# A change to a kernel

A Trainium2 kernel in raw Bass. Each change is traced through the code before it is run; then its result is given, and at the end why.

## The inputs

From the reference program:

~~~python
D_MODEL = 1024
BATCH = 1
SEQ = 256
DEPTH = 1
EPS = 1e-5
HYENA_WIDTH = D_MODEL // 2
SHORT_CONV = 3
FILTER_EMB_DIM = 17
FILTER_BANDS = (FILTER_EMB_DIM - 1) // 2
FILTER_HIDDEN = 64
DECAY_TARGET = 1e-2
FAST_DECAY_PCT = 0.3
SLOW_DECAY_PCT = 1.5
ATTN_HEADS = 4
ATTN_HEAD_DIM = 64
ATTN_V_DIM = 2 * ATTN_HEAD_DIM
ATTN_WIDTH = ATTN_HEADS * ATTN_V_DIM
Q_BLOCK = 128
N_BRANCHES = 2
IN_COLS = 3 * HYENA_WIDTH + 3 * ATTN_WIDTH + N_BRANCHES * D_MODEL
N_EXPERTS = 32
TOP_K = 4
D_EXPERT = D_MODEL
SWIGLU_LIMIT = 7.0
SWIGLU_ALPHA = 1.702
EXPERT_BLOCK = 256
kernel_name = "hybrid_hyena_diffattn_moe_adaln"
~~~

The reference program's inputs, by name, type and shape:

~~~text
x: float32 [1, 256, 1024]
c: float32 [1, 1024]
w_ada: float32 [1, 1024, 6144]
b_ada: float32 [1, 6144]
norm_mix_g: float32 [1, 1024]
w_in: float32 [1, 1024, 5120]
b_in: float32 [1, 5120]
hy_conv_w: float32 [1, 3, 1536]
hy_conv_b: float32 [1, 1536]
filt_w1: float32 [1, 17, 64]
filt_b1: float32 [1, 64]
filt_w2: float32 [1, 64, 64]
filt_b2: float32 [1, 64]
filt_w3: float32 [1, 64, 64]
filt_b3: float32 [1, 64]
filt_w4: float32 [1, 64, 1024]
filt_freq: float32 [1, 64]
hy_d_skip: float32 [1, 512]
lambda_qk: float32 [1, 4, 64]
attn_subln_g: float32 [1, 128]
w_hy_out: float32 [1, 512, 1024]
w_attn_out: float32 [1, 512, 1024]
w_mix_out: float32 [1, 1024, 1024]
norm_ffn_g: float32 [1, 1024]
w_router: float32 [1, 1024, 32]
b_router: float32 [1, 32]
w_gate_up: float32 [1, 32, 1024, 2048]
b_gate_up: float32 [1, 32, 2048]
w_down: float32 [1, 32, 1024, 1024]
b_down: float32 [1, 32, 1024]
final_norm_g: float32 [1024]
~~~

## The kernel

This version passes the check below. Parts that the changes do not touch are left out, as marked.

~~~python
import math
from contextlib import ExitStack
import concourse.bass as bass
from concourse import mybir
F32 = mybir.dt.float32
I32 = mybir.dt.int32
U32 = mybir.dt.uint32
ALU = mybir.AluOpType
ACT = mybir.ActivationFunctionType
AX = mybir.AxisListType
P = 128
D = 1024
L = 256
TT = L // P
KD = D // P
HW = 512
CT = HW // P
HEADS = 4
E = 32
TOPK = 4
FE = 1024
SLOTS = 64
ITEMS = 48
EXTRA = ITEMS - E
EPS = 1e-5
LAM_INIT = 0.2
SLOPES = [2.0 ** (-8.0 * (h + 1) / HEADS) for h in range(HEADS)]
TWO_PI = 2.0 * math.pi
TAB = {}
# ... lines 30 to 34 left out
TABW = _at
# ... lines 36 to 70 left out
def build(nc, a, out):
    with ExitStack() as ctx:
        regions = {}
        top = [0]
        def region(name, words):
            regions[name] = (top[0], words)
            top[0] += words
        for name, words in (
                ("ring", 24576), ("dft", 1024), ("inv", 1024), ("qm", 2048), ("ur", 12 * 258), ("uc", 3072),
                ("kf", 2560), ("x", 2048), ("adr", 1536), ("on", 512), ("xn", 2048), ("ht", 2048),
                ("kt", 1024), ("ve", 1024), ("sc", 1024), ("at", 512), ("ab", 512),
                ("g1b", 1024), ("g2b", 1024), ("gub", 1024),
                ("tab", TABW), ("prm", 128), ("prmT", 128), ("lam", 256), ("bv", 512), ("br", 32),
                ("cs", 256), ("mask", 128), ("modc", 48), ("tiny", 1040)):
            region(name, words)
        arena = ctx.enter_context(nc.sbuf_tensor("arena", [P, top[0]], F32))
        table_i = ctx.enter_context(nc.sbuf_tensor("table_i", [1, 64], I32))
        ps = ctx.enter_context(nc.psum_tensor("ps", [P, 8, 512], F32))
        def at(name, off=0, words=None):
            o, w = regions[name]
            words = w - off if words is None else words
            assert off + words <= w, name
            return arena[:, o + off:o + off + words]
        def tab(name):
            o, w = TAB[name]
            return at("tab", o, w)
        def span(name, off, words):
            o = regions[name][0] + off
            return arena[:, o:o + words]
# ... lines 100 to 102 left out
        NJ, NC = 4, 2
# ... lines 104 to 110 left out
        Y = at("ur", 0, 2048).rearrange("p (f c) -> p f c", f=4)
# ... lines 112 to 138 left out
        cs = at("cs").rearrange("p (k r) -> p k r", k=KD)
        wr = at("lam").rearrange("p (k e) -> p k e", k=KD)
        wr_scaled = at("cs").rearrange("p (k e) -> p k e", k=KD)
        modc = at("modc").rearrange("p (g q j) -> p g q j", g=3, q=4)
# ... lines 143 to 147 left out
        tiny_at = [0]
        def tiny(words):
            o = tiny_at[0]
            tiny_at[0] += words
            return at("tiny", o, words)
        ss, rs, ss4 = tiny(2), tiny(2), tiny(4)
# ... lines 154 to 166 left out
        M = tiny(64).rearrange("p (t e) -> p t e", t=TT)
        G = tiny(64).rearrange("p (t e) -> p t e", t=TT)
# ... lines 169 to 181 left out
        GT = oh_words
        hTp = at("ht", 0, 1024).rearrange("p (k s) -> p k s", k=KD)
        Sel = at("ht", 1024, 256).rearrange("p (t s) -> p t s", t=TT)
        Wt = at("ht", 1280, 256).rearrange("p (t s) -> p t s", t=TT)
        Wtmp = at("ht", 1536, 256).rearrange("p (t s) -> p t s", t=TT)
        Pw = at("ht", 1792, 256).rearrange("p (t q) -> p t q", t=TT)
        actT = tab("dist").rearrange("p (j s) -> p j s", j=4)
        u_sb, s_sb, g_sb = at("kf", 2024, 512), at("g1b", 0, 512), at("g1b", 512, 512)
        t_sb = act_o = u_sb
        mask = at("mask").rearrange("p (i s) -> p i s", i=2)
        fin = at("xn").rearrange("p (t d) -> p t d", t=TT)
        zT = at("sc", 0, 256)
        w1, w2, w3 = at("sc", 256, 64), at("sc", 320, 64), at("sc", 384, 64)
        hid = at("qm", 0, 256)
        ang, turns = at("kt", 0, 256), at("kt", 256, 256)
        C_C, C_BHY, C_BQ, C_BK, C_BG, C_W, C_CB, C_DS, C_SG, C_F = 0, 8, 20, 24, 28, 44, 80, 92, 96, 97
        def col(c, p0=0, p1=P):
            return prmT[p0:p1, c:c + 1]
        def sem(name):
            return ctx.enter_context(nc.semaphore(name))
        names = """tab_in x_in prm_in filt_in decay_in dft_in inv_in ada_in lam_in bv_in br_in wr_in gain_in
# ... lines 203 to 207 left out
            u_ps u_sb v_sb vT_rdy vt_ps vt_sb V_ps Y_rdy yT_ps yhy_rdy lam_a lam_e
            s_ps s_sb negm_rdy exp_done a_rdy aT_ps aT_sb o_ps o_sq on_rdy oT_ps oT_sb
            rb_ps rb_sb pj_ps pj_sb gat_rdy mix_ps x1_rdy x2_rdy x1_sq  x1T_ps bc_sb x1T_dve x1T_act exc_sb
            log_ps top_rdy top_exp m_rdy rank_ps cnt_ps cnt_sb ex_ps g_all gt_ps gt_sb tables sel0_rdy m01_rdy ga0_act ga0_dve
            consumed tr_done sc_done ga_done pt_done
            g_rdy sig_rdy act_rdy actT_rdy y_rdy ga_sb pt_sb sel_rdy wt_rdy mask_rdy
            sc_tile fin_sq fin_rdy dve_step act_step dve_loop pool_step""".split()
        S = {n: sem(n) for n in names}
        s_front = [sem(f"front_in{j}") for j in range(6)]
        s_slot = [sem(f"slot_in{k}") for k in range(11)]
        s_last = [sem(f"last_down_in{c}") for c in range(4)]
        pj_bank = (0, 1, 4, 5)
        class Steps:
            def __init__(self, eng, s, base=0):
                self.eng, self.s, self.base, self.n = eng, s, base, 0
            def __call__(self, ins):
                ins.then_inc(self.s, 1)
                self.n += 1
                self.eng.wait_ge(self.s, self.base + self.n)
            def start(self, ins):
                ins.then_inc(self.s, 1)
                self.n += 1
        def sig(eng, ins, name, value):
            ins.then_inc(S[name], 1)
            eng.wait_ge(S[name], value)
# ... lines 233 to 253 left out
        def block_view(b):
            kind = b[0]
            k = {"ada": 2, "in": 8, "hy": 4, "att": 4, "mix": 4}[kind]
            return ring[where[b] % 6].rearrange("p (k n) -> p k n", k=k)
        w_gu, w_dn = a["w_gate_up"], a["w_down"]
        in8, in9, hy, att, mix0, mix1 = (ring[where[b] % 6] for b in blocks[-6:])
        slots = [in8, span("dft", 0, 4096), in9, hy, att, span("ur", 4096, 4096), span("kt", 0, 4096), mix0, mix1,
                 span("ur", 0, 4096), span("x", 0, 4096)]
        NS = len(slots)
        A0, DA, B0, DB, PAIR = 0, NJ, NJ + NC, 2 * NJ + NC, 2 * (NJ + NC)
        FIXED = E // 2 - 1
        fixed_slot = [(PAIR * FIXED + i) % NS for i in range(DB)]
        uses_before = [sum(n % NS == k for n in range(PAIR * FIXED)) for k in range(NS)]
        def place(p, i):
            if isinstance(p, int):
                n = PAIR * p + i
                return slots[n % NS], s_slot[n % NS], 16 * (n // NS + 1)
            k = fixed_slot[i]
            return slots[k], s_slot[k], p * 16 + 16 * (uses_before[k] + 1 - FIXED)
        def piece(c):
            return slots[fixed_slot[DA + c // 2]][:, 2048 * (c % 2):2048 * (c % 2 + 1)]
        def used(p, i):
            return p * PAIR + i
        fgB = slots[fixed_slot[A0]][:, 0:D]
        junk = slots[fixed_slot[A0 + 1]][:, 0:2048]
        block = ctx.enter_context(nc.Block())
        @block.sync
        def _(sp):
            def wait_used(b):
                kind, i, j = b
                if kind == "ada":
# ... lines 285 to 302 left out
            for n, b in enumerate(blocks):
# ... lines 304 to 308 left out
                elif n == 2:
                    sp.dma_start(dft, a["t_dft"].rearrange("(t p) f -> p t f", p=P)).then_inc(S["dft_in"], 16)
            def gate_up(place_, expert, j):
                dst, landed, _ = place_
                src = w_gu[expert, j] if isinstance(expert, int) else w_gu[bass.ds(expert, 1), j]\
                    .rearrange("o p n -> p (o n)")
                sp.dma_start(dst, src).then_inc(landed, 16)
            def down(place_, expert, c):
                dst, landed, _ = place_
                src = w_dn[expert, c] if isinstance(expert, int) else w_dn[bass.ds(expert, 1), c]\
                    .rearrange("o p n -> p (o n)")
                sp.dma_start(dst, src).then_inc(landed, 16)
            wait_used(blocks[-6])
            gate_up(place(0, 0), 0, 0)
# ... lines 323 to 340 left out
            down(place(0, DB), 1, 0)
            def free(p, i):
                sp.wait_ge(S["consumed"], used(p, i - NS + 1))
            def pair_of(p, e_a, e_b):
                for j in range(NJ):
                    free(p, A0 + j)
                    gate_up(place(p, A0 + j), e_a, j)
                for c in range(NC):
                    if isinstance(p, int):
                        free(p, DA + c)
                    else:
                        sp.wait_ge(S["consumed"], used(p, c - 1))
                    down(place(p, DA + c), e_a, c)
                for j in range(NJ):
                    free(p, B0 + j)
                    gate_up(place(p, B0 + j), e_b, j)
                if isinstance(p, int):
                    for c in range(NC):
                        free(p, DB + c)
                        down(place(p, DB + c), e_b, c)
                else:
                    for c in range(4):
                        sp.wait_ge(S["consumed"], used(p, DA + c // 2 + 1))
                        sp.dma_start(piece(c), w_dn[bass.ds(e_b, 1), c // 2, :, 2048 * (c % 2):2048 * (c % 2 + 1)]
                                     .rearrange("o p n -> p (o n)")).then_inc(s_last[c], 16)
            def expert_of(index):
                return sp.value_load(table_i[0:1, bass.ds(index, 1)], min_val=0, max_val=E - 1)
            free(0, DB + 1)
            down(place(0, DB + 1), 1, 1)
            for p in range(1, FIXED):
                pair_of(p, 2 * p, 2 * p + 1)
            sp.wait_ge(S["tables"], 2)
            n_pairs = sp.value_load(table_i[0:1, 48:49], min_val=E // 2, max_val=ITEMS // 2)
            with sp.Fori(FIXED, n_pairs) as p:
                pair_of(p, expert_of(p * 2), expert_of(p * 2 + 1))
            q = sp.value_load(table_i[0:1, 49:50], min_val=E // 2 - 1, max_val=ITEMS // 2 - 1)
            sp.wait_ge(S["consumed"], used(q, DA))
            sp.dma_start(fgB, a["final_norm_g"][:].partition_broadcast(P)).then_inc(S["fg_in"], 16)
            for t in range(TT):
                for h in range(2):
                    sp.wait_ge(S["fin_rdy"], 2 * t + h + 1)
                    sp.dma_start(out[0, t * P:(t + 1) * P, 512 * h:512 * (h + 1)], fin[:, t, 512 * h:512 * (h + 1)])\
                        .then_inc(S["out_done"], 16)
            sp.wait_ge(S["out_done"], 16 * TT * 2)
        @block.gpsimd
        def _(pool):
            nc.gpsimd.memset(prm, 0.0).then_inc(S["prm_zero"], 1)
            pool.wait_ge(S["filt_sb"], TT)
            pool.wait_ge(S["kB_ps"], 2)
            nc.gpsimd.memset(uraw[:, :, 0:1], 0.0).then_inc(S["pad_zero"], 1)
            nc.gpsimd.memset(uraw[:, :, 257:258], 0.0).then_inc(S["pad_zero"], 1)
        @block.tensor
        def _(pe):
            mm = pe.matmul
            def bank(b, n=512, o=0):
                return ps[:, b, o:o + n]
            def front_in(b):
                n = where[b]
                pe.wait_ge(s_front[n % 6], 16 * (n // 6 + 1))
                return block_view(b)
# ... lines 401 to 403 left out
            pe.wait_ge(S["filt_in"], 16 * 5)
            mm(ps[0:64, 0, 0:256], w1[0:17, :], zT[0:17, :], start=True, stop=True).then_inc(S["f1_ps"], 1)
            pe.wait_ge(S["hid_1"], 1)
            mm(ps[0:64, 1, 0:256], w2[0:64, :], hid[0:64, :], start=True, stop=True).then_inc(S["f2_ps"], 1)
            pe.wait_ge(S["hid_2"], 1)
            mm(ps[0:64, 2, 0:256], w3[0:64, :], hid[0:64, :], start=True, stop=True).then_inc(S["f3_ps"], 1)
            def ada_first(b, js):
                for j in js:
# ... lines 412 to 425 left out
            def ada_cols(g, b):
                for j in range(4):
                    last = pe.transpose(bank(b, 128, j * 128), adr[g][:, j * P:(j + 1) * P], ident)
                return last
# ... lines 430 to 439 left out
            for s in range(2):
                for t in range(TT):
                    mm(bank(4 + 2 * s + t), hid[0:64, t * P:(t + 1) * P], w4[0:64, s * HW:(s + 1) * HW],
                       start=True, stop=True).then_inc(S["f4_ps"], 1)
            ada_first(3, (1,))
            pe.wait_ge(S["xn_rdy"], 1)
# ... lines 446 to 614 left out
            def mixed(t, c0, n, k):
                return mm(bank(7 if c0 == 768 else 2 * t + c0 // 512, n), merged[:, k, t * P:(t + 1) * P],
                          mix[k // 4][:, k % 4, c0:c0 + n], start=(k == 0), stop=(k == KD - 1), skip_group_check=True)
# ... lines 618 to 665 left out
            def add_x1(t, h):
                mm(bank(2 * t + h), ident, x1[:, t, h * 512:(h + 1) * 512], start=True, stop=False, skip_group_check=True)
# ... lines 668 to 677 left out
            pe.wait_ge(S["gub_in"], 32)
            pe.wait_ge(S["mask_rdy"], 1)
            biases(0)
            add_x1(1, 0)
# ... lines 682 to 698 left out
            def expert_sums():
                pe.wait_ge(S["cnt_sb"], 2)
                mm(bank(1, 48, 384), cntT2[0:E, :], tri[0:E, 0:48], start=True, stop=True).then_inc(S["ex_ps"], 1)
            def gather(p):
                pe.wait_ge(S["sel_rdy"], p + 1)
                for half in range(2):
                    b = 7 - half
                    if half and isinstance(p, int) and p == 1:
                        pe.wait_ge(S["gt_sb"], 1)
                    for kk in range(4):
                        k = 4 * half + kk
                        for t in range(TT):
                            last = mm(bank(b, 128, kk * 128), xn[:, t, k * P:(k + 1) * P], Sel[:, t, :],
                                      start=(t == 0), stop=(t == TT - 1))
                    last.then_inc(S["ga_done"], 1)
            def gate_up_block(p, s, j):
                w, landed, count = place(p, (B0 if s else A0) + j)
                pe.wait_ge(landed, count)
                for kk in range(2):
                    k = 2 * j + kk
                    for b in range(2):
                        for h in range(2):
                            o = kk * 2048 + b * 1024 + h * 512
                            last = mm(ps[64 * h:64 * h + 64, 4 + b, :], hTp[:, k, s * 64:(s + 1) * 64],
                                      w[:, o:o + 512], start=False, stop=(k == KD - 1))
                last.then_inc(S["consumed"], 1)
            def gate_up(p, s):
                biases(s)
                for j in range(NJ):
                    gate_up_block(p, s, j)
            def act_transpose():
                for j in range(4):
                    last = pe.transpose(bank(7, 128, j * 128), act_o[:, j * P:(j + 1) * P], ident)
                last.then_inc(S["tr_done"], 1)
            def down(pieces):
                n = KD // len(pieces)
                for c, (rows, landed, count) in enumerate(pieces):
                    pe.wait_ge(landed, count)
                    for qq in range(n):
                        q = n * c + qq
                        lhs = actT[:, q % 4, (q // 4) * 64:(q // 4) * 64 + 64]
                        for h in range(2):
                            last = mm(ps[64 * h:64 * h + 64, 6, :], lhs,
                                      rows[:, qq * D + h * 512:qq * D + (h + 1) * 512],
                                      start=(q == 0), stop=(q == 7))
                    if q % 4 == 3:
                        last.then_inc(S["consumed"], 1)
            def scatter(stop):
                for t in range(TT):
                    for h in range(2):
                        last = mm(bank(2 * t + h), Pw[:, t, :], y[:, h * 512:(h + 1) * 512],
                                  start=False, stop=stop, skip_group_check=True)
                    if stop and t < TT - 1:
                        last.then_inc(S["sc_tile"], 1)
                last.then_inc(S["sc_done"], 1)
            def place_weights():
                for t in range(TT):
                    last = pe.transpose(bank(7, 128, t * 128), Wt[:, t, :], ident)
                last.then_inc(S["pt_done"], 1)
            pe.wait_ge(S["sel0_rdy"], 1)
            gather0(0, 0)
            gather0(0, 1)
            pe.wait_ge(S["sel_rdy"], 1)
            gather0(1, 0).then_inc(S["ga_done"], 1)
            gather0(1, 1).then_inc(S["ga_done"], 1)
            for j in range(NJ):
                if j % 2:
# ... lines 766 to 769 left out
                if j < 2:
                    gather0(0, j + 2)
                    gather0(1, j + 2).then_inc(S["ga_done"], 1)
                if j == 0:
                    counts()
# ... lines 775 to 783 left out
            def down_bias():
                pe.wait_ge(S["gt_sb"], 1)
                pe.wait_ge(S["bd_sb"], 1)
                for t in range(TT):
                    for h in range(2):
                        mm(bank(2 * t + h), GT[64:64 + E, t * P:(t + 1) * P], b_down[64:64 + E, h * 512:(h + 1) * 512],
                           start=False, stop=False, skip_group_check=True)
            def down_a(p):
                pe.wait_ge(S["act_rdy"], p * 2 + 1)
                act_transpose()
                pe.wait_ge(S["actT_rdy"], p * 2 + 1)
                down([place(p, DA + c) for c in range(NC)])
            def gate_up_b(p):
                gate_up(p, 1)
                pe.wait_ge(S["y_rdy"], p * 2 + 1)
                if isinstance(p, int) and p == 0:
                    expert_weights_turned()
                gather(p + 1)
            def down_b(p):
                pe.wait_ge(S["ga_sb"], p * 2 + 1)
                pe.wait_ge(S["act_rdy"], p * 2 + 2)
                act_transpose()
                pe.wait_ge(S["actT_rdy"], p * 2 + 2)
                pe.wait_ge(S["wt_rdy"], p + 1)
                place_weights()
                pe.wait_ge(S["ga_sb"], p * 2 + 2)
                if isinstance(p, int):
                    down([place(p, DB + c) for c in range(NC)])
                else:
                    down([(piece(c), s_last[c], p * 16 + 16 * (1 - FIXED)) for c in range(4)])
            down_a(0)
            gate_up_b(0)
            down_b(0)
            def pair_of(p):
                pe.wait_ge(S["mask_rdy"], p + 1)
                gate_up(p, 0)
                pe.wait_ge(S["y_rdy"], p * 2)
                pe.wait_ge(S["pt_sb"], p)
                scatter(False)
                down_a(p)
                gate_up_b(p)
                down_b(p)
            for p in range(1, FIXED):
                pair_of(p)
            down_bias()
            pe.wait_ge(S["tables"], 2)
            n_pairs = pe.value_load(table_i[0:1, 48:49], min_val=E // 2, max_val=ITEMS // 2)
            with pe.Fori(FIXED, n_pairs) as p:
                pair_of(p)
            pe.wait_ge(S["y_rdy"], n_pairs * 2)
            pe.wait_ge(S["pt_sb"], n_pairs)
            scatter(True)
        @block.scalar
        def _(act):
            A = nc.scalar.activation
            step = Steps(act, S["act_step"])
            for dst, name in ((zT[0:17, :], a["t_z"]), (w1[0:17, :], a["filt_w1"][0]), (w2[0:64, :], a["filt_w2"][0]),
                              (w3[0:64, :], a["filt_w3"][0]), (w4[0:64, :], a["filt_w4"][0])):
                act.dma_start(dst, name).then_inc(S["filt_in"], 16)
            act.dma_start(x, a["x"][0].rearrange("(t p) d -> p t d", p=P)).then_inc(S["x_in"], 16)
            for q in range(4):
# ... lines 845 to 859 left out
            def sine(n):
                act.wait_ge(S[f"ang_{n}"], 1)
                A(hid[0:64, :], ang[0:64, :], ACT.Sin).then_inc(S[f"hid_{n}"], 1)
# ... lines 863 to 865 left out
            for t in range(TT):
                A(xn[:, t, :], x[:, t, :], ACT.Square, accum_out=ss[:, t:t + 1]).then_inc(S["x_sq"], 1)
            bias_rows(1)
            bias_rows(2)
# ... lines 870 to 950 left out
            def row_squares(t, h, ready):
# ... lines 952 to 954 left out
                A(squares, x1[:, t, 512 * h:512 * (h + 1)], ACT.Square,
                  accum_out=ss4[:, 2 * t + h:2 * t + h + 1]).then_inc(S["x1_sq"], 1)
            def columns_in(t, half):
                act.wait_ge(S["x1T_ps"], 1 + t + half * t)
                A(hT[:, 4 * half:4 * half + 4, t * P:(t + 1) * P],
                  ps[:, 5, :].rearrange("p (k t) -> p k t", k=4), ACT.Copy).then_inc(S["x1T_act"], 1)
            row_squares(0, 0, 1)
            row_squares(0, 1, 2)
# ... lines 963 to 966 left out
            for n in range(2):
                act.wait_ge(S["ga_done"], 2 * n + 1)
                for c in range(2):
                    k = 4 * n + c
                    last = A(hTp[:, k, :], ps[:, 7, (2 * n + c) * P:(2 * n + c + 1) * P], ACT.Identity, scale=gs2(k), bias=sh2(k))
                last.then_inc(S["ga0_act"], 1)
            act.wait_ge(S["top_rdy"], 1)
            A(gexp, gexp, ACT.Exp).then_inc(S["top_exp"], 1)
            def sigmoid(i):
                act.wait_ge(S["g_rdy"], i + 1)
                A(s_sb, g_sb, ACT.Sigmoid, scale=1.702).then_inc(S["sig_rdy"], 1)
            def act_copy(i):
                act.wait_ge(S["tr_done"], i + 1)
                A(actT.rearrange("p j s -> p (j s)"), ps[:, 7, :], ACT.Copy).then_inc(S["actT_rdy"], 1)
            def gathered_half(p, half):
                act.wait_ge(S["ga_done"], p * 2 + (half + 3))
                for kk in range(4):
                    k = 4 * half + kk
                    last = A(hTp[:, k, :], ps[:, 7 - half, kk * P:(kk + 1) * P], ACT.Identity,
                             scale=gs2(k), bias=sh2(k))
                last.then_inc(S["ga_sb"], 1)
            def gathered(p):
                for half in range(2):
                    gathered_half(p, half)
            def pair_of(p):
                sigmoid(p * 2)
                act_copy(p * 2)
                sigmoid(p * 2 + 1)
                if isinstance(p, int) and p == 0:
                    act.wait_ge(S["gt_ps"], 1)
                    A(GT[64:64 + E, :], ps[0:E, 6, 0:256], ACT.Copy).then_inc(S["gt_sb"], 1)
                gathered(p + 1)
                act_copy(p * 2 + 1)
            pair_of(0)
            act.wait_ge(S["tables"], 2)
            n_pairs = act.value_load(table_i[0:1, 48:49], min_val=E // 2, max_val=ITEMS // 2)
            with act.Fori(1, n_pairs) as p:
                pair_of(p)
            for t in range(TT):
                if t < TT - 1:
                    act.wait_ge(S["sc_tile"], t + 1)
                else:
                    act.wait_ge(S["sc_done"], n_pairs)
                for h in range(2):
                    A(junk[:, 512 * (2 * t + h):512 * (2 * t + h + 1)], ps[:, 2 * t + h, :], ACT.Square,
                      accum_out=ss4[:, 2 * t + h:2 * t + h + 1]).then_inc(S["fin_sq"], 1)
        @block.vector
        def _(v):
            V = nc.vector
            step = Steps(v, S["dve_step"])
            def rstd1(dst, src, n, done=None):
                m, t = nwt[:, 0:1], nwt[:, 4:5]
                step(V.tensor_scalar(m, src, -0.5 / n, -0.5 * EPS, ALU.mult, ALU.add))
                step(V.tensor_scalar(dst.bitcast(I32), m.bitcast(I32), -0.5, float(0x5F3759DF - 1077936128), ALU.mult, ALU.add))
                for n in range(3):
                    step(V.scalar_tensor_tensor(t, dst, m, dst, ALU.mult, ALU.mult))
                    last = V.scalar_tensor_tensor(dst, t, 1.5, dst, ALU.add, ALU.mult)
                    if n < 2 or done is None:
                        step(last)
                if done is not None:
                    last.then_inc(done, 1)
            def rstd_start(dst, src, n):
                w = dst.shape[1]
                m = nwt[:, 0:w]
                step(V.tensor_scalar(m, src, 1.0 / n, EPS, ALU.mult, ALU.add))
                step(V.tensor_scalar(dst.bitcast(I32), m.bitcast(I32), -0.5, float(0x5F3759DF), ALU.mult, ALU.add))
            def rstd_round(dst, done=None):
                w = dst.shape[1]
                m, t = nwt[:, 0:w], nwt[:, 4:4 + w]
# ... lines 1036 to 1040 left out
                else:
                    last.then_inc(done, 1)
            def rstd(dst, src, n, done=None):
                rstd_start(dst, src, n)
                rstd_round(dst)
                rstd_round(dst)
                rstd_round(dst, done)
# ... lines 1048 to 1065 left out
            step(V.tensor_tensor(cb, at("cs", 0, 8), prmT[:, C_C:C_C + 8], ALU.mult))
# ... lines 1067 to 1194 left out
            def head_squares(t):
                v.wait_ge(S["o_sq"], t + 1)
                step(V.tensor_reduce(oss, at("bv").rearrange("p (h e) -> p h e", h=HEADS), AX.X, ALU.add))
# ... lines 1198 to 1252 left out
            def rows_of(p):
                src = ohI[:, bass.ds(p * 2, 2)] if not isinstance(p, int) else ohI[:, 2 * p:2 * p + 2]
                V.tensor_copy(mask, src.unsqueeze(2).to_broadcast([P, 2, SLOTS])).then_inc(S["mask_rdy"], 1)
# ... lines 1256 to 1313 left out
            columns_gathered(0)
            def blocks_beyond(dst, cnt, tmp, signal=None):
                step(V.tensor_scalar(dst, cnt, 64.0, None, ALU.is_gt))
                for n, edge in enumerate((128.0, 192.0)):
# ... lines 1318 to 1325 left out
            def positions():
# ... lines 1327 to 1336 left out
                step(V.tensor_reduce(pk, pos_k, AX.X, ALU.add))
            def activate(i, done, st):
                v.wait_ge(S["consumed"], done)
                sig(v, V.tensor_scalar(g_sb, ps[:, 4, :], 7.0, None, ALU.min), "g_rdy", i + 1)
                st(V.tensor_scalar(u_sb, ps[:, 5, :], 7.0, -7.0, ALU.min, ALU.max))
                st(V.scalar_tensor_tensor(t_sb, u_sb, 1.0, g_sb, ALU.add, ALU.mult))
                v.wait_ge(S["sig_rdy"], i + 1)
                V.tensor_tensor(act_o, t_sb, s_sb, ALU.mult).then_inc(S["act_rdy"], 1)
            def select(st):
                for k in range(TOPK):
                    for t in range(TT):
                        s = pk[:, k, t:t + 1]
                        if k == 0:
                            ins = V.tensor_scalar(Sel[:, t, :], iota, s, None, ALU.is_equal)
                        else:
                            ins = V.scalar_tensor_tensor(Sel[:, t, :], iota, s, Sel[:, t, :], ALU.is_equal, ALU.add)
                        st(ins)
                for t in range(TT):
                    ins = V.tensor_scalar(Sel[:, t, :], Sel[:, t, :], rs[:, t:t + 1], None, ALU.mult)
                    if t == TT - 1:
                        ins.then_inc(S["sel_rdy"], 1)
                    else:
                        st(ins)
            def weigh(st):
                for k in range(TOPK):
                    for t in range(TT):
                        dst = Wt if k == 0 else Wtmp
                        st(V.tensor_scalar(dst[:, t, :], iota, pk[:, k, t:t + 1], gk[:, k, t:t + 1],
                                           ALU.is_equal, ALU.mult))
                    if k == TOPK - 1:
                        V.tensor_tensor(Wt, Wt, Wtmp, ALU.add).then_inc(S["wt_rdy"], 1)
                    elif k:
                        st(V.tensor_tensor(Wt, Wt, Wtmp, ALU.add))
            def advance(st):
                st(V.tensor_scalar(pk, pk, -128.0, None, ALU.add))
            def y_copy(done, s):
                v.wait_ge(S["consumed"], done)
                for h in range(2):
                    last = V.tensor_tensor(y[64 * s:64 * s + 64, 512 * h:512 * (h + 1)], ps[64 * h:64 * h + 64, 6, :],
                                           gate2B[64 * h:64 * h + 64, 512 * h:512 * (h + 1)], ALU.mult)
                last.then_inc(S["y_rdy"], 1)
            def placed(p):
                v.wait_ge(S["pt_done"], p + 1)
                V.tensor_copy(Pw.rearrange("p t q -> p (t q)"), ps[:, 7, 0:256]).then_inc(S["pt_sb"], 1)
            v.wait_ge(S["ex_ps"], 1)
            sig(v, V.tensor_copy(exc, ps[:, 1, 384:432]), "exc_sb", 1)
            positions()
# ... lines 1384 to 1389 left out
            def expert_weights():
                for k in range(TOPK):
                    g2 = gk[:, k, :].unsqueeze(2).to_broadcast([P, TT, E])
                    if k == 0:
                        sig(v, V.tensor_tensor(G, oh[:, 0, :, :], g2, ALU.mult), "g_all", 1)
                    else:
                        step(V.tensor_tensor(wrk, oh[:, k, :, :], g2, ALU.mult))
                        sig(v, V.tensor_tensor(G, G, wrk, ALU.add), "g_all", k + 1)
            def item_tables():
                step(V.tensor_tensor(cmpI, inc.unsqueeze(1).to_broadcast([P, EXTRA, E]),
                                     tab("item")[:, 0:EXTRA].unsqueeze(2).to_broadcast([P, EXTRA, E]), ALU.is_le))
                step(V.tensor_reduce(ef[:, E:ITEMS], cmpI, AX.X, ALU.add))
                step(V.tensor_scalar(ef[:, E:ITEMS], ef[:, E:ITEMS], float(E - 1), None, ALU.min))
                step(V.memset(ohI[:, ITEMS:ITEMS + 2], 0.0))
                step(V.tensor_scalar(ohI[:, E:ITEMS], ef[:, E:ITEMS], lane, None, ALU.is_equal))
                step(V.tensor_scalar(tmpe[:, 0:8], tab("odd"), exc[:, 40:41], None, ALU.is_le))
                step(V.tensor_reduce(pairs_f[:, 0:1], tmpe[:, 0:8], AX.X, ALU.add))
                step(V.tensor_scalar(pairs_f[:, 0:1], pairs_f[:, 0:1], float(E // 2), None, ALU.add))
                sig(v, V.tensor_copy(table_i[0:1, 0:ITEMS], ef[0:1, :]), "tables", 1)
                for n in range(1, 3):
                    step(V.tensor_scalar(pairs_f[:, n:n + 1], pairs_f[:, 0:1], -float(n), None, ALU.add))
                sig(v, V.tensor_copy(table_i[0:1, 48:51], pairs_f[0:1, 0:3]), "tables", 2)
            def down_bias_scaled():
                v.wait_ge(S["bc_sb"], 4)
                v.wait_ge(S["bd_in"], 16)
                sig(v, V.tensor_tensor(b_down[64:64 + E, :], b_down[64:64 + E, :], gate2B[64:64 + E, :], ALU.mult), "bd_sb", 1)
            def pair_of(p, st):
                if isinstance(p, int):
                    activate(0, used(0, DA), st)
                else:
                    y_copy(used(p, 0), 1)
                    activate(p * 2, used(p, DA), st)
                    v.wait_ge(S["pt_done"], p)
                weigh(st)
                v.wait_ge(S["wt_rdy"], p + 1)
                advance(st)
                v.wait_ge(S["ga_done"], p * 2 + 4)
                select(st)
                if not isinstance(p, int):
                    v.wait_ge(S["sc_done"], p)
                y_copy(used(p, B0), 0)
                if isinstance(p, int):
                    expert_weights()
                    item_tables()
                activate(p * 2 + 1, used(p, DB), st)
                rows_of(p + 1)
                placed(p)
            pair_of(0, step)
            down_bias_scaled()
            v.wait_ge(S["tables"], 2)
            n_pairs = v.value_load(table_i[0:1, 48:49], min_val=E // 2, max_val=ITEMS // 2)
            PER = 2 * 2 + (TOPK * TT + TOPK - 2) + 1 + (TOPK * TT + 1)
            with v.Fori(1, n_pairs) as p:
                st = Steps(v, S["dve_loop"], p * PER - PER)
                pair_of(p, st)
                assert st.n == PER, (st.n, PER)
            y_copy(used(n_pairs, 0), 1)
            v.wait_ge(S["fg_in"], 16)
            for t in range(TT):
                v.wait_ge(S["fin_sq"], 2 * t + 2)
                step(V.tensor_tensor(ss[:, t:t + 1], ss4[:, 2 * t:2 * t + 1], ss4[:, 2 * t + 1:2 * t + 2], ALU.add))
                rstd1(rs[:, t:t + 1], ss[:, t:t + 1], D)
                for h in range(2):
                    V.scalar_tensor_tensor(fin[:, t, 512 * h:512 * (h + 1)], ps[:, 2 * t + h, :], rs[:, t:t + 1],
                                           fgB[:, 512 * h:512 * (h + 1)], ALU.mult, ALU.mult).then_inc(S["fin_rdy"], 1)
def kernel(**inputs):
    import numpy as np
    import concourse.bacc as bacc
    from concourse.bass_utils import run_bass_kernel_spmd
    nc = bacc.Bacc("TRN2", target_bir_lowering=False, num_devices=1, dynamic_dma_scratch_size=1024)
    arrays, aps = {}, {}
    for name, value in list(inputs.items()) + list(host_tables().items()):
        v = np.asarray(value)
        if name == "w_gate_up":
            v = v[0].reshape(E, 4, 2, P, 2 * FE).transpose(0, 1, 3, 2, 4).reshape(E, 4, P, 4 * FE)
        elif name == "w_down":
            v = v[0].reshape(E, 2, 4, P, D).transpose(0, 1, 3, 2, 4).reshape(E, 2, P, 4 * D)
        v = np.ascontiguousarray(v)
        arrays["in_" + name] = v
        aps[name] = nc.dram_tensor("in_" + name, v.shape, mybir.dt.from_np(v.dtype), kind="ExternalInput").ap()
    out = nc.dram_tensor("out_0", (1, L, D), F32, kind="ExternalOutput").ap()
    build(nc, aps, out)
    r = run_bass_kernel_spmd(nc, [arrays], core_ids=[0])
    return r.results[0]["out_0"]
~~~

## The check

Each version is built for the chip and then run in the instruction-level simulator with its race detector on. The run must end, and the outputs must be finite and agree with the reference within bounds. A version can fail by a data race, a semaphore race, a deadlock, NaN or inf, wrong values, a read of memory that it has not written, or a refusal by the build. The simulator fills memory that was never written with NaN and refuses most reads of bytes that still belong to an earlier tile.

## Change 1, to the kernel above

~~~diff
--- before.py
+++ after.py
@@ -81,7 +81,7 @@
                 ("kt", 1024), ("ve", 1024), ("sc", 1024), ("at", 512), ("ab", 512),
                 ("g1b", 1024), ("g2b", 1024), ("gub", 1024),
                 ("tab", TABW), ("prm", 128), ("prmT", 128), ("lam", 256), ("bv", 512), ("br", 32),
-                ("cs", 256), ("mask", 128), ("modc", 48), ("tiny", 1040)):
+                ("cs", 256), ("mask", 128), ("actT2", 512), ("modc", 48), ("tiny", 1040)):
             region(name, words)
         arena = ctx.enter_context(nc.sbuf_tensor("arena", [P, top[0]], F32))
         table_i = ctx.enter_context(nc.sbuf_tensor("table_i", [1, 64], I32))
@@ -186,6 +186,7 @@
         Wtmp = at("ht", 1536, 256).rearrange("p (t s) -> p t s", t=TT)
         Pw = at("ht", 1792, 256).rearrange("p (t q) -> p t q", t=TT)
         actT = tab("dist").rearrange("p (j s) -> p j s", j=4)
+        actT2 = at("actT2").rearrange("p (j s) -> p j s", j=4)
         u_sb, s_sb, g_sb = at("kf", 2024, 512), at("g1b", 0, 512), at("g1b", 512, 512)
         t_sb = act_o = u_sb
         mask = at("mask").rearrange("p (i s) -> p i s", i=2)
@@ -211,7 +212,7 @@
             log_ps top_rdy top_exp m_rdy rank_ps cnt_ps cnt_sb ex_ps g_all gt_ps gt_sb tables sel0_rdy m01_rdy ga0_act ga0_dve
             consumed tr_done sc_done ga_done pt_done
             g_rdy sig_rdy act_rdy actT_rdy y_rdy ga_sb pt_sb sel_rdy wt_rdy mask_rdy
-            sc_tile fin_sq fin_rdy dve_step act_step dve_loop pool_step""".split()
+            sc_part fin_sq fin_rs fin_act fin_rdy loop_y dve_step act_step dve_loop pool_step""".split()
         S = {n: sem(n) for n in names}
         s_front = [sem(f"front_in{j}") for j in range(6)]
         s_slot = [sem(f"slot_in{k}") for k in range(11)]
@@ -262,7 +263,8 @@
         NS = len(slots)
         A0, DA, B0, DB, PAIR = 0, NJ, NJ + NC, 2 * NJ + NC, 2 * (NJ + NC)
         FIXED = E // 2 - 1
-        fixed_slot = [(PAIR * FIXED + i) % NS for i in range(DB)]
+        L_B, L_DA, L_DB = NJ, 2 * NJ, 2 * NJ + NC
+        fixed_slot = [(PAIR * FIXED + i) % NS for i in range(NS)]
         uses_before = [sum(n % NS == k for n in range(PAIR * FIXED)) for k in range(NS)]
         def place(p, i):
             if isinstance(p, int):
@@ -271,11 +273,11 @@
             k = fixed_slot[i]
             return slots[k], s_slot[k], p * 16 + 16 * (uses_before[k] + 1 - FIXED)
         def piece(c):
-            return slots[fixed_slot[DA + c // 2]][:, 2048 * (c % 2):2048 * (c % 2 + 1)]
+            return slots[fixed_slot[0 if c // 2 else L_DB]][:, 2048 * (c % 2):2048 * (c % 2 + 1)]
         def used(p, i):
             return p * PAIR + i
-        fgB = slots[fixed_slot[A0]][:, 0:D]
-        junk = slots[fixed_slot[A0 + 1]][:, 0:2048]
+        fgB = slots[fixed_slot[1]][:, 0:D]
+        junk = slots[fixed_slot[2]][:, 0:2048]
         block = ctx.enter_context(nc.Block())
         @block.sync
         def _(sp):
@@ -346,23 +348,30 @@
                     free(p, A0 + j)
                     gate_up(place(p, A0 + j), e_a, j)
                 for c in range(NC):
-                    if isinstance(p, int):
-                        free(p, DA + c)
-                    else:
-                        sp.wait_ge(S["consumed"], used(p, c - 1))
+                    free(p, DA + c)
                     down(place(p, DA + c), e_a, c)
                 for j in range(NJ):
                     free(p, B0 + j)
                     gate_up(place(p, B0 + j), e_b, j)
-                if isinstance(p, int):
-                    for c in range(NC):
-                        free(p, DB + c)
-                        down(place(p, DB + c), e_b, c)
-                else:
-                    for c in range(4):
-                        sp.wait_ge(S["consumed"], used(p, DA + c // 2 + 1))
-                        sp.dma_start(piece(c), w_dn[bass.ds(e_b, 1), c // 2, :, 2048 * (c % 2):2048 * (c % 2 + 1)]
-                                     .rearrange("o p n -> p (o n)")).then_inc(s_last[c], 16)
+                for c in range(NC):
+                    free(p, DB + c)
+                    down(place(p, DB + c), e_b, c)
+            def looped_pair(p, e_a, e_b):
+                sp.wait_ge(S["loop_y"], p + (1 - FIXED))
+                for j in range(NJ):
+                    free(p, j)
+                    gate_up(place(p, j), e_a, j)
+                for j in range(NJ):
+                    free(p, L_B + j)
+                    gate_up(place(p, L_B + j), e_b, j)
+                for c in range(NC):
+                    free(p, L_DA + c)
+                    down(place(p, L_DA + c), e_a, c)
+                for c in range(4):
+                    if c % 2 == 0:
+                        free(p, L_DB + c // 2)
+                    sp.dma_start(piece(c), w_dn[bass.ds(e_b, 1), c // 2, :, 2048 * (c % 2):2048 * (c % 2 + 1)]
+                                 .rearrange("o p n -> p (o n)")).then_inc(s_last[c], 16)
             def expert_of(index):
                 return sp.value_load(table_i[0:1, bass.ds(index, 1)], min_val=0, max_val=E - 1)
             free(0, DB + 1)
@@ -372,13 +381,13 @@
             sp.wait_ge(S["tables"], 2)
             n_pairs = sp.value_load(table_i[0:1, 48:49], min_val=E // 2, max_val=ITEMS // 2)
             with sp.Fori(FIXED, n_pairs) as p:
-                pair_of(p, expert_of(p * 2), expert_of(p * 2 + 1))
+                looped_pair(p, expert_of(p * 2), expert_of(p * 2 + 1))
             q = sp.value_load(table_i[0:1, 49:50], min_val=E // 2 - 1, max_val=ITEMS // 2 - 1)
-            sp.wait_ge(S["consumed"], used(q, DA))
+            sp.wait_ge(S["consumed"], used(q, NJ))
             sp.dma_start(fgB, a["final_norm_g"][:].partition_broadcast(P)).then_inc(S["fg_in"], 16)
             for t in range(TT):
                 for h in range(2):
-                    sp.wait_ge(S["fin_rdy"], 2 * t + h + 1)
+                    sp.wait_ge(S["fin_rdy" if t else "fin_act"], h + 1)
                     sp.dma_start(out[0, t * P:(t + 1) * P, 512 * h:512 * (h + 1)], fin[:, t, 512 * h:512 * (h + 1)])\
                         .then_inc(S["out_done"], 16)
             sp.wait_ge(S["out_done"], 16 * TT * 2)
@@ -712,7 +721,7 @@
                                       start=(t == 0), stop=(t == TT - 1))
                     last.then_inc(S["ga_done"], 1)
             def gate_up_block(p, s, j):
-                w, landed, count = place(p, (B0 if s else A0) + j)
+                w, landed, count = place(p, (A0, B0 if isinstance(p, int) else L_B)[s] + j)
                 pe.wait_ge(landed, count)
                 for kk in range(2):
                     k = 2 * j + kk
@@ -730,26 +739,26 @@
                 for j in range(4):
                     last = pe.transpose(bank(7, 128, j * 128), act_o[:, j * P:(j + 1) * P], ident)
                 last.then_inc(S["tr_done"], 1)
-            def down(pieces):
+            def down(pieces, act=actT, out_bank=6):
                 n = KD // len(pieces)
                 for c, (rows, landed, count) in enumerate(pieces):
                     pe.wait_ge(landed, count)
                     for qq in range(n):
                         q = n * c + qq
-                        lhs = actT[:, q % 4, (q // 4) * 64:(q // 4) * 64 + 64]
+                        lhs = act[:, q % 4, (q // 4) * 64:(q // 4) * 64 + 64]
                         for h in range(2):
-                            last = mm(ps[64 * h:64 * h + 64, 6, :], lhs,
+                            last = mm(ps[64 * h:64 * h + 64, out_bank, :], lhs,
                                       rows[:, qq * D + h * 512:qq * D + (h + 1) * 512],
                                       start=(q == 0), stop=(q == 7))
                     if q % 4 == 3:
                         last.then_inc(S["consumed"], 1)
-            def scatter(stop):
+            def scattered(t, h, stop):
+                return mm(bank(2 * t + h), Pw[:, t, :], y[:, h * 512:(h + 1) * 512],
+                          start=False, stop=stop, skip_group_check=True)
+            def scatter():
                 for t in range(TT):
                     for h in range(2):
-                        last = mm(bank(2 * t + h), Pw[:, t, :], y[:, h * 512:(h + 1) * 512],
-                                  start=False, stop=stop, skip_group_check=True)
-                    if stop and t < TT - 1:
-                        last.then_inc(S["sc_tile"], 1)
+                        last = scattered(t, h, False)
                 last.then_inc(S["sc_done"], 1)
             def place_weights():
                 for t in range(TT):
@@ -807,10 +816,7 @@
                 pe.wait_ge(S["wt_rdy"], p + 1)
                 place_weights()
                 pe.wait_ge(S["ga_sb"], p * 2 + 2)
-                if isinstance(p, int):
-                    down([place(p, DB + c) for c in range(NC)])
-                else:
-                    down([(piece(c), s_last[c], p * 16 + 16 * (1 - FIXED)) for c in range(4)])
+                down([place(p, DB + c) for c in range(NC)])
             down_a(0)
             gate_up_b(0)
             down_b(0)
@@ -819,20 +825,43 @@
                 gate_up(p, 0)
                 pe.wait_ge(S["y_rdy"], p * 2)
                 pe.wait_ge(S["pt_sb"], p)
-                scatter(False)
+                scatter()
                 down_a(p)
                 gate_up_b(p)
                 down_b(p)
             for p in range(1, FIXED):
                 pair_of(p)
             down_bias()
+            def looped_pair(p):
+                pe.wait_ge(S["mask_rdy"], p + 1)
+                pe.wait_ge(S["y_rdy"], p * 2)
+                gate_up(p, 0)
+                pe.wait_ge(S["pt_sb"], p)
+                scatter()
+                pe.wait_ge(S["act_rdy"], p * 2 + 1)
+                act_transpose()
+                gate_up(p, 1)
+                pe.wait_ge(S["actT_rdy"], p * 2 + 1)
+                gather(p + 1)
+                pe.wait_ge(S["act_rdy"], p * 2 + 2)
+                pe.wait_ge(S["ga_sb"], p * 2 + 1)
+                act_transpose()
+                down([place(p, L_DA + c) for c in range(NC)], actT, 4)
+                pe.wait_ge(S["actT_rdy"], p * 2 + 2)
+                pe.wait_ge(S["wt_rdy"], p + 1)
+                place_weights()
+                pe.wait_ge(S["ga_sb"], p * 2 + 2)
+                down([(piece(c), s_last[c], p * 16 + 16 * (1 - FIXED)) for c in range(4)], actT2, 5)
             pe.wait_ge(S["tables"], 2)
             n_pairs = pe.value_load(table_i[0:1, 48:49], min_val=E // 2, max_val=ITEMS // 2)
             with pe.Fori(FIXED, n_pairs) as p:
-                pair_of(p)
+                looped_pair(p)
+            pe.wait_ge(S["pt_sb"], n_pairs)
+            pe.wait_ge(S["loop_y"], n_pairs + (1 - FIXED))
+            scattered(0, 0, True).then_inc(S["sc_part"], 1)
             pe.wait_ge(S["y_rdy"], n_pairs * 2)
-            pe.wait_ge(S["pt_sb"], n_pairs)
-            scatter(True)
+            for t, h in ((0, 1), (1, 0), (1, 1)):
+                scattered(t, h, True).then_inc(S["sc_part"], 1)
         @block.scalar
         def _(act):
             A = nc.scalar.activation
@@ -975,9 +1004,9 @@
             def sigmoid(i):
                 act.wait_ge(S["g_rdy"], i + 1)
                 A(s_sb, g_sb, ACT.Sigmoid, scale=1.702).then_inc(S["sig_rdy"], 1)
-            def act_copy(i):
+            def act_copy(i, dst=actT):
                 act.wait_ge(S["tr_done"], i + 1)
-                A(actT.rearrange("p j s -> p (j s)"), ps[:, 7, :], ACT.Copy).then_inc(S["actT_rdy"], 1)
+                A(dst.rearrange("p j s -> p (j s)"), ps[:, 7, :], ACT.Copy).then_inc(S["actT_rdy"], 1)
             def gathered_half(p, half):
                 act.wait_ge(S["ga_done"], p * 2 + (half + 3))
                 for kk in range(4):
@@ -997,19 +1026,28 @@
                     A(GT[64:64 + E, :], ps[0:E, 6, 0:256], ACT.Copy).then_inc(S["gt_sb"], 1)
                 gathered(p + 1)
                 act_copy(p * 2 + 1)
+            def looped_pair(p):
+                sigmoid(p * 2)
+                act_copy(p * 2)
+                sigmoid(p * 2 + 1)
+                gathered(p + 1)
+                act_copy(p * 2 + 1, actT2)
             pair_of(0)
+            with act.Fori(1, FIXED) as p:
+                pair_of(p)
             act.wait_ge(S["tables"], 2)
             n_pairs = act.value_load(table_i[0:1, 48:49], min_val=E // 2, max_val=ITEMS // 2)
-            with act.Fori(1, n_pairs) as p:
-                pair_of(p)
+            with act.Fori(FIXED, n_pairs) as p:
+                looped_pair(p)
             for t in range(TT):
-                if t < TT - 1:
-                    act.wait_ge(S["sc_tile"], t + 1)
-                else:
-                    act.wait_ge(S["sc_done"], n_pairs)
                 for h in range(2):
+                    act.wait_ge(S["sc_part"], 2 * t + h + 1)
                     A(junk[:, 512 * (2 * t + h):512 * (2 * t + h + 1)], ps[:, 2 * t + h, :], ACT.Square,
                       accum_out=ss4[:, 2 * t + h:2 * t + h + 1]).then_inc(S["fin_sq"], 1)
+            act.wait_ge(S["fin_rs"], 1)
+            for h in range(2):
+                A(fin[:, 0, 512 * h:512 * (h + 1)], fin[:, 0, 512 * h:512 * (h + 1)], ACT.Copy, scale=rs[:, 0:1])\
+                    .then_inc(S["fin_act"], 1)
         @block.vector
         def _(v):
             V = nc.vector
@@ -1369,11 +1407,13 @@
                         st(V.tensor_tensor(Wt, Wt, Wtmp, ALU.add))
             def advance(st):
                 st(V.tensor_scalar(pk, pk, -128.0, None, ALU.add))
-            def y_copy(done, s):
+            def y_copy(done, s, out_bank=6, first_half=None):
                 v.wait_ge(S["consumed"], done)
                 for h in range(2):
-                    last = V.tensor_tensor(y[64 * s:64 * s + 64, 512 * h:512 * (h + 1)], ps[64 * h:64 * h + 64, 6, :],
+                    last = V.tensor_tensor(y[64 * s:64 * s + 64, 512 * h:512 * (h + 1)], ps[64 * h:64 * h + 64, out_bank, :],
                                            gate2B[64 * h:64 * h + 64, 512 * h:512 * (h + 1)], ALU.mult)
+                    if h == 0 and first_half:
+                        last.then_inc(S[first_half], 1)
                 last.then_inc(S["y_rdy"], 1)
             def placed(p):
                 v.wait_ge(S["pt_done"], p + 1)
@@ -1434,24 +1474,49 @@
                 activate(p * 2 + 1, used(p, DB), st)
                 rows_of(p + 1)
                 placed(p)
+            def looped_pair(p, st):
+                activate(p * 2, used(p, NJ), st)
+                v.wait_ge(S["pt_done"], p)
+                weigh(st)
+                v.wait_ge(S["wt_rdy"], p + 1)
+                advance(st)
+                v.wait_ge(S["ga_done"], p * 2 + 4)
+                select(st)
+                activate(p * 2 + 1, used(p, L_DA), st)
+                rows_of(p + 1)
+                v.wait_ge(S["sc_done"], p)
+                y_copy(used(p, L_DB), 0, 4)
+                placed(p)
+                y_copy(used(p, PAIR), 1, 5, "loop_y")
             pair_of(0, step)
             down_bias_scaled()
-            v.wait_ge(S["tables"], 2)
-            n_pairs = v.value_load(table_i[0:1, 48:49], min_val=E // 2, max_val=ITEMS // 2)
             PER = 2 * 2 + (TOPK * TT + TOPK - 2) + 1 + (TOPK * TT + 1)
-            with v.Fori(1, n_pairs) as p:
+            with v.Fori(1, FIXED) as p:
                 st = Steps(v, S["dve_loop"], p * PER - PER)
                 pair_of(p, st)
                 assert st.n == PER, (st.n, PER)
-            y_copy(used(n_pairs, 0), 1)
+            y_copy(used(FIXED, 0), 1, 6, "loop_y")
+            v.wait_ge(S["tables"], 2)
+            n_pairs = v.value_load(table_i[0:1, 48:49], min_val=E // 2, max_val=ITEMS // 2)
+            with v.Fori(FIXED, n_pairs) as p:
+                st = Steps(v, S["dve_loop"], p * PER - PER)
+                looped_pair(p, st)
+                assert st.n == PER, (st.n, PER)
             v.wait_ge(S["fg_in"], 16)
-            for t in range(TT):
+            def scaled_by_g(h):
+                v.wait_ge(S["sc_part"], h + 1)
+                step(V.tensor_tensor(fin[:, 0, 512 * h:512 * (h + 1)], ps[:, h, :], fgB[:, 512 * h:512 * (h + 1)], ALU.mult))
+            def final_rstd(t, done=None):
                 v.wait_ge(S["fin_sq"], 2 * t + 2)
                 step(V.tensor_tensor(ss[:, t:t + 1], ss4[:, 2 * t:2 * t + 1], ss4[:, 2 * t + 1:2 * t + 2], ALU.add))
-                rstd1(rs[:, t:t + 1], ss[:, t:t + 1], D)
-                for h in range(2):
-                    V.scalar_tensor_tensor(fin[:, t, 512 * h:512 * (h + 1)], ps[:, 2 * t + h, :], rs[:, t:t + 1],
-                                           fgB[:, 512 * h:512 * (h + 1)], ALU.mult, ALU.mult).then_inc(S["fin_rdy"], 1)
+                rstd1(rs[:, t:t + 1], ss[:, t:t + 1], D, done)
+            scaled_by_g(0)
+            scaled_by_g(1)
+            final_rstd(0, S["fin_rs"])
+            final_rstd(1)
+            for h in range(2):
+                V.scalar_tensor_tensor(fin[:, 1, 512 * h:512 * (h + 1)], ps[:, 2 + h, :], rs[:, 1:2],
+                                       fgB[:, 512 * h:512 * (h + 1)], ALU.mult, ALU.mult).then_inc(S["fin_rdy"], 1)
 def kernel(**inputs):
     import numpy as np
     import concourse.bacc as bacc
~~~

### Trace

1. The diff, in order.
- Regions: `actT2`, 512 words, goes in before `modc`; only `modc` and `tiny` shift. A view of it is added.
- Semaphores: `sc_tile` leaves; `sc_part`, `fin_rs`, `fin_act`, `loop_y` enter.
- Slots: `L_B, L_DA, L_DB` = 4, 8, 10; `fixed_slot` has 11 entries; `piece`, `fgB`, `junk` move.
- SP: `pair_of` is static only; `looped_pair` loads A, B, DA, then four pieces; the tail waits change.
- PE: `gate_up_block` index, `down` with activation buffer and bank, `scatter` split, a `looped_pair` using banks 4 and 5 for down, and a tail with four `sc_part` increments.
- ACT: loop split at 15, `actT2` copy, a tail on `sc_part`, in-place scaling of `fin[:, 0]`.
- DVE: `y_copy` bank and first-half signal, loop split, `looped_pair`, a new tail.

2. Space. Growth is 2048 bytes per partition. The named regions without `TABW` come to 55288 words before the change, and `TABW` is left out, so the total cannot be formed.

3. Slots. 180 % 11 = 4, so `fixed_slot` = [4,5,6,7,8,9,10,0,1,2,3]; `uses_before` is 17 for slots 0..3 and 16 for the rest. At p = 15, `place` index 0 expects 16*(16+1) on slot 4, its 17th load. Index 7 expects 16*18 on slot 0, its 18th load. Each of indices 0..9 is loaded once per trip, so p = 16 expects 16 more. Index 10 and the second use of index 0 signal `s_last[c]`, with 16 at p = 15. The counts match.

4. Is slot index 0 overwritten early on trip 16? `free(16, 0)` waits only for 192-10 = 182, while the pieces in that slot are consumed at 192. But `sp.wait_ge(S["loop_y"], p + (1 - FIXED))` asks for 2, and the second increment comes from `y_copy(used(15, PAIR), 1, 5, "loop_y")`, behind consumed >= 192. Closed. Inside a trip, c = 2 waits `free(p, 11)` = 12p+1, the consumption of index 0.

5. `consumed` on PE: A gives 12p+4, B 12p+8, DA 12p+10, the pieces 12p+12 (increments at q = 3 and q = 7). DVE waits 12p+4, 12p+8, 12p+10, 12p+12. They agree at p = 15 (184, 188, 190, 192) and at later trips.

6. Banks 4 and 5. `gate_up(p, 0)` follows `y_rdy` >= 2p; after DVE's trip 14 that count is 29 and the extra `y_copy` makes 30. `gate_up(p, 1)` follows `act_rdy` 2p+1, after both PSUM reads. Down into 4 follows `act_rdy` 2p+2; down into 5 comes later still. The y reads of 4 and 5 finish before the next trip's `y_rdy` wait. `biases` is left out.

7. Banks 6 and 7. The first transpose in 7 follows `pt_sb` >= p. `gather(p + 1)` follows `actT_rdy` 2p+1. The second transpose follows `ga_sb` 2p+1; `place_weights` follows `actT_rdy` 2p+2. Bank 6 holds only gather half 1, read before `ga_sb` 2p+2; on trip 15 its old y was read before `y_rdy` 30. Clean.

8. SBUF. Does `activate(2p+1)` overwrite `act_o` while it is transposed? It waits for 12p+8, signalled by matmuls after that transpose, and the Trainium skill's TensorE page says matmuls complete in program order. `rows_of(p+1)` also comes after 12p+8. `Pw` and `y` are rewritten after `sc_done` >= p. `Wt` waits `pt_done` >= p, `Sel` waits `ga_done` 2p+4. `actT2` is written after `tr_done` 2p+2 and read after `actT_rdy` 2p+2. `PER` = 4+10+1+9 = 24 for both bodies, so `dve_loop` continues unbroken.

9. Is there a cycle? PE B needs only act(2p). The gather needs `select`, which DVE does before waiting for 12p+8, already given by PE. `y_copy(…, 4)` precedes `placed`, while PE does DA before `place_weights`. ACT's order sigmoid, copy, sigmoid, gather, copy matches. No deadlock.

10. Tail, PE. `loop_y` ends at 1 + n_pairs - 15, as awaited; it marks y's first 512 columns. `scattered(0, 0)` raises `sc_part` to 1; the others follow `y_rdy` 2*n_pairs. `fgB` is slot 5, free at 12q+2 with a wait for 12q+4; `junk` is slot 6. The pieces use slots 3 and 4, so neither overlaps.

11. Tail, readers of bank 0. ACT: `act.wait_ge(S["sc_part"], 2 * t + h + 1)`, at t = 0, h = 0 the value 1, then Square reads `ps[:, 0, :]`. DVE: `v.wait_ge(S["sc_part"], h + 1)`, also 1, then `tensor_tensor` reads `ps[:, h, :]`, bank 0, all partitions. Does anything order the two? The old tail had DVE wait `fin_sq` >= 2t+2 before its PSUM reads. Now that wait stands only in `final_rstd`, after both `scaled_by_g` calls. ACT waits for nothing from DVE before `fin_rs`. `fg_in` cannot hold DVE back reliably, as its DMA starts at consumed 12q+4, far earlier. Both reads are released by the same increment and cover 512 columns. Bank 1 repeats this at `sc_part` 2.

12. Does read against read matter? The Trainium skill's PSUM page states that ScalarE and VectorE reading one bank and quadrant together raise `PSUM_COLLISION`, reads included, with wrong data. The values would be the same only if the two were serialized, and no line does that.

13. Rest of the tail. `fin[:, 0]` is written by DVE steps before `fin_rs`, then scaled on ACT in SBUF, and SP waits `fin_act` h+1. `fin` overlaps `xn`, whose last gather precedes `sc_part` 1. DVE reads banks 2 and 3 after `fin_sq` 4. One PSUM input per VectorE instruction: legal.

14. Weighing. The loop's slots, banks and counts close. The fault is the unordered ACT and DVE reading of PSUM banks 0 and 1 in the tail, released together on every schedule. The forecast is a bank conflict. The remaining doubt is whether the check counts two reads as a conflict, along with the SBUF total that could not be formed.

Verdict before the run: it fails with a data race (chance of passing: 42 in 100).

### Result

The version failed with a data race.

~~~text
PsumBankConflict: PSUM bank conflict (core 0): Activation READ(ps) and the earlier DVE READ(ps) both use PSUM bank 0, partitions 0-31, and nothing orders them: the earlier instruction is DVE instruction #935 and engine Activation is only synchronized with DVE instructions through #933.
Prior Instruction I-5564 : DVE TensorTensor wait:S[sc_part]>=1 out=[dt.float32@arena_set+41496:[[56914, 128], [1, 512]]] in=[dt.float32@ps_set:[[4096, 128], [1, 512]], dt.float32@arena_set+32768:[[56914, 128], [1, 512]]] op=AluOpType.mult  update:S[dve_step]++1
Current Instruction I-4353 : ACT Activation wait:S[sc_part]>=1 out=[dt.float32@arena_set+45592:[[56914, 128], [1, 512]], dt.float32@arena_set+55878:[[56914, 128], [1, 1]]] in=[dt.float32@ps_set:[[4096, 128], [1, 512]], 0, 1, 0] func=ActivationFunctionType.Square  update:S[fin_sq]++1
~~~

## Trying a fix

Step 11 found it: DVE's TensorTensor (#935, I-5564) and ACT's Square (I-4353) both wait `sc_part` >= 1 and read bank 0; ACT is synchronized only through #933. `scaled_by_g` must follow that Square, and bank 1's too, which `fin_sq` >= h + 1 supplies.

~~~diff
--- before.py
+++ after.py
@@ -1505,5 +1505,5 @@
             v.wait_ge(S["fg_in"], 16)
             def scaled_by_g(h):
-                v.wait_ge(S["sc_part"], h + 1)
+                v.wait_ge(S["fin_sq"], h + 1)
                 step(V.tensor_tensor(fin[:, 0, 512 * h:512 * (h + 1)], ps[:, h, :], fgB[:, 512 * h:512 * (h + 1)], ALU.mult))
             def final_rstd(t, done=None):
~~~

ACT's squares raise `fin_sq` in the order of banks 0, 1, 2, 3, each after its own `sc_part`, so DVE reads bank h behind both PE's write and ACT's read. Banks 2 and 3 already wait for 4. ACT needs nothing from DVE before `fin_rs`, so no cycle arises, and no count or space changes. The remaining risk is a fault later in the tail or in the values that the early stop hid. Chance of passing: 90 in 100.

The patched version ran through, but was refused by a rule of the check.

~~~text
negative_wait: it waits on a semaphore against a negative constant, or a register that may be negative, for which a chip waits for ever: leave such a wait out: ['PE_tmp_4031']
~~~

### A second try, on top of the first

The bank conflict is gone and the patched version ran through; a rule that the first stop hid now refuses `PE_tmp_4031`, a PE register. The line is likely `pe.wait_ge(S["loop_y"], n_pairs + (1 - FIXED))`: it is the only PE wait added by the change that subtracts, 14, from a loaded register. The value is really 2 to 10, as `n_pairs` is 16 to 24, but the rule likely does not carry the load's bounds; `p * 16 + 16 * (1 - FIXED)`, on a loop counter, was in the passing kernel. The repair tried here makes the subtraction unnecessary and keeps the wait. DVE's `pair_of` makes 14 second-half copies for p = 1 to 14, so counting those too makes `loop_y` end at 14 + 1 + (`n_pairs` - 15) = `n_pairs`. SP's matching wait becomes `p`.

~~~diff
--- before.py
+++ after.py
@@ -358,5 +358,5 @@
                     down(place(p, DB + c), e_b, c)
             def looped_pair(p, e_a, e_b):
-                sp.wait_ge(S["loop_y"], p + (1 - FIXED))
+                sp.wait_ge(S["loop_y"], p)
                 for j in range(NJ):
                     free(p, j)
@@ -858,5 +858,5 @@
                 looped_pair(p)
             pe.wait_ge(S["pt_sb"], n_pairs)
-            pe.wait_ge(S["loop_y"], n_pairs + (1 - FIXED))
+            pe.wait_ge(S["loop_y"], n_pairs)
             scattered(0, 0, True).then_inc(S["sc_part"], 1)
             pe.wait_ge(S["y_rdy"], n_pairs * 2)
@@ -1458,5 +1458,5 @@
                     activate(0, used(0, DA), st)
                 else:
-                    y_copy(used(p, 0), 1)
+                    y_copy(used(p, 0), 1, 6, "loop_y")
                     activate(p * 2, used(p, DA), st)
                     v.wait_ge(S["pt_done"], p)
~~~

Both waits keep their places with no negative term. At p = 15 SP waits for 15, reached by the copy after DVE's fixed loop; each later trip adds one, and PE's tail waits for the last. All increments come from DVE in order, and `PER` is untouched because the copies take no step. The risk is that the refused register belongs to another PE wait, one the unchanged kernel shares, which seems unlikely. Chance of passing: 88 in 100.

The patched version passed the check.

The run confirms both cures together, though not on a chip: each of the tail's DVE reads of banks 0 and 1 follows ACT's Square of that bank, and no register wait is refused. The first patch gives up same-bank overlap; DVE may still read bank 0 while ACT squares bank 1. The recount of `loop_y` releases SP and PE at the same copies as before, so it adds no order. Its edits were not tested separately.

## Why change 1 failed

The rule that decides the conflict comes from the Trainium skill's PSUM page: ScalarE and VectorE accesses to one bank and quadrant need an order, even when both only read. The replaced tail had it, since DVE waited for `fin_sq` at `2 * t + 2` before its reads of those banks. A chip would be harmed when the reads overlap: the page measured `PSUM_COLLISION` on every execute of overlapped ScalarE and VectorE reads, with mostly wrong data.

The second run's rule is another: a semaphore wait must not be set against a register that may be negative, because a chip waits for ever on a negative value. `item_tables` makes `n_pairs` at least 16, so the register came out at 2 or more here and this wait by itself would not have hung. The second patch therefore only satisfies the rule: the program waits for the same copies as before, and the fault that a chip would meet is cured by the first patch. Counting `loop_y` from DVE's trip 1 gives PE the plain `n_pairs`.

The trace in hindsight. Steps 11 and 12 decided the first fault. Step 14 overstates with "released together on every schedule": DVE must still issue the h = 1 half of its last `y_copy` and pass `fg_in`, so the reads are unordered on every schedule but need not overlap. The first result settles the doubt about two reads, and the build ran, so the space doubt is settled too. Step 10 counted `loop_y` rightly but did not ask about the form of its wait, which the second run refused; in the patched version the count ends at `n_pairs`. Step 6 left `biases` unseen.

To carry over. When two of TensorE, ScalarE and VectorE access the same PSUM bank and quadrant, check that one engine's access waits for the other's completion, even when both only read; a shared wait on the matmul's semaphore does not order two readers. Leave no wait against a count that may be negative; where the count would subtract from a loaded register, starting the semaphore's count earlier is one way to avoid it.
